# A change to a kernel

A Trainium2 kernel in raw Bass. Each change is traced through the code before it is run; then its result is given, and at the end why.

## The inputs

From the reference program:

~~~python
D_MODEL = 1024
BATCH = 1
SEQ = 256
DEPTH = 1
N_META = 16
HEAD_DIM = 64
MIX_WIDTH = D_MODEL
W_A = MIX_WIDTH // 2
W_B = MIX_WIDTH - W_A
N_HEADS_A = W_A // HEAD_DIM
N_HEADS_B = W_B // HEAD_DIM
CONV_A_WIDTH = 3
CONV_B_WIDTH = 31
IN_PROJ_WIDTH = 3 * W_A + 2 * W_B
D_FF = ((8 * D_MODEL // 3 + 255) // 256) * 256
RMS_EPS = 1e-6
LN_EPS = 1e-5
DEPTH_2 = 2
BLOCK = 128
EPS = 1e-6
SB_HEADS = 8
SW_HEADS = 8
SW_KV_HEADS = 2
SW_GROUP = SW_HEADS // SW_KV_HEADS
WINDOW = 128
SB_WIDTH = SB_HEADS * HEAD_DIM
SW_Q_WIDTH = SW_HEADS * HEAD_DIM
SW_KV_WIDTH = SW_KV_HEADS * HEAD_DIM
EVEN_SPLITS = [SB_WIDTH, SB_WIDTH, SB_WIDTH, SW_Q_WIDTH, SW_KV_WIDTH, SW_KV_WIDTH]
EVEN_IN_WIDTH = sum(EVEN_SPLITS)
EVEN_OUT_WIDTH = SB_WIDTH + SW_Q_WIDTH
REL_BUCKETS = 32
REL_MAX_DIST = 128
MLA_HEADS = 16
MLA_NOPE_DIM = 64
MLA_ROPE_DIM = 32
MLA_V_DIM = 64
MLA_Q_RANK = 384
MLA_KV_RANK = 256
MLA_DOWN_WIDTH = MLA_Q_RANK + MLA_KV_RANK + MLA_ROPE_DIM
ROPE_THETA = 10000.0
def setup_inputs(seed=0):
    out = dict(first_inputs(seed))
    for name, value in second_inputs(seed + 1).items():
        if name != "x":
            out[name + "_2"] = value
    return out
def setup_inputs(seed=0):
    import zlib
    import numpy as np
    out = dict(_drawn_inputs(seed))
    spreads = {}
    factors = {'conv_b_bias': 2.803,
     'ln_b_bias': 5.278,
     'attn_norm_2': 6.967,
     'ffn_norm_2': 4.388,
     'even_sinks_2': 8.0,
     'mla_q_norm_2': 8.0,
     'mla_kv_norm_2': 8.0,
     'final_norm_2': 2.839}
    for name, (base, spread) in spreads.items():
        noise = np.random.default_rng([zlib.crc32(name.encode()), seed]).standard_normal(out[name].shape)
        drawn = base * np.exp(spread * noise) if base else spread * noise
        out[name] = __import__('jax').numpy.asarray(drawn.astype(out[name].dtype))
    for name, factor in factors.items():
        out[name] = (out[name] * factor).astype(out[name].dtype)
    return out
~~~

## The kernel

This version passes the check below. Parts that the changes do not touch are left out, as marked.

~~~python
from contextlib import ExitStack
import concourse.bass as bass
import concourse.mybir as mybir
import numpy as np
from concourse.alu_op_type import AluOpType as ALU
F32, F32R, I32 = mybir.dt.float32, mybir.dt.float32r, mybir.dt.int32
ACT = mybir.ActivationFunctionType
P = 128
D = 1024
KT = D // P
T = 256
NB = T // P
META = 16
TM = T + META
# ... lines 15 to 50 left out
C_ID, C_MSB, C_MLA, C_FR, C_SG, C_PAR, C_TRI, C_OH, C_NM = 0, 128, 384, 640, 641, 642, 644, 772, 1155
# ... lines 52 to 57 left out
N_EARLY = 8
# ... lines 59 to 68 left out
def constants():
    c = np.zeros((P, C_END), np.float32)
    i = np.arange(P)
    c[:, C_ID:C_ID + P] = i[:, None] == i[None, :]
# ... lines 73 to 91 left out
def build(nc, a, out):
    ctx = ExitStack()
    with ctx:
# ... lines 95 to 101 left out
        x0f = sb("x0", [P, 2 * KT * TM], F32R)
        x1f = sb("x1", [P, 2 * KT * T], F32R)
        xi = x0f[:, :].rearrange("p (k a t) -> p k a t", a=2, t=TM)
# ... lines 105 to 113 left out
        con = sb("con", [P, C_TRI])
# ... lines 115 to 117 left out
        oner = sb("oner", [P, P], F32R)
# ... lines 119 to 121 left out
        rB = sb("rB", [P, TM])
# ... lines 123 to 133 left out
        bank = [ctx.enter_context(nc.psum_tensor(f"bank{i}", [P, 512], F32)) for i in range(8)]
# ... lines 135 to 147 left out
        gstage = un[0:N_EARLY, 4480:4480 + P]
# ... lines 149 to 155 left out
        va_ = [un[:, TM * j:TM * (j + 1)] for j in range(8)]
        b1 = [un[:, 8 * TM + T * j:8 * TM + T * (j + 1)] for j in range(2)]
# ... lines 158 to 163 left out
        GP = PAD + TM
        gb = un[:, 3072:3072 + CT * GP].rearrange("p (c t) -> p c t", t=GP)
        U0 = 3072 + CT * GP
        ub = un[:, U0:U0 + CT * TM].rearrange("p (c t) -> p c t", t=TM)
        Z0 = U0 + CT * TM
# ... lines 169 to 179 left out
        ident = con[:, C_ID:C_ID + P]
        ones = oner[:, :].bitcast(F32)
# ... lines 182 to 188 left out
        id_landed, gain_landed = sem("id_landed"), sem("gain_landed")
        misc_landed, out_landed = sem("misc_landed"), sem("out_landed")
        S = {}
        def g(name):
            if name not in S:
                S[name] = sem(name)
            return S[name]
# ... lines 196 to 219 left out
        def _(sp):
# ... lines 221 to 228 left out
            for j in range(20):
                if j == R:
                    sp.dma_start(con[:, P:C_TRI], a["shapes"][:, P:C_TRI]).then_inc(con_landed, 16)
# ... lines 232 to 324 left out
                         w[:, 0:D].rearrange("p (k h c) -> p k h c", k=KT, h=4))]
            n = DK[j % 3] * P if name.startswith("down") else D
            return [(src[:, 0:n], w[:, 0:n])]
        def acc_tile(stage, j):
            if stage == "out":
                return bank[j // 2][:, T * (j % 2):T * (j % 2 + 1)]
            return bank[(TILE0[stage] + j) % 4][:, 0:T]
        def stick_banks(i):
            return ((bank[4], bank[5]), (bank[6], bank[0]), (bank[2], bank[3]))[i % 3]
        def score_banks(base, i):
            if base == 0:
                return (bank[2], bank[3]) if i % 2 else (bank[6], bank[0])
            return (bank[2], bank[3]) if i % 2 else (bank[4], bank[5])
        def turn_bank(base, n):
            return (bank[4], bank[5])[n % 2] if base == 0 else (bank[6], bank[0])[n % 2]
        def out_bank(b, half):
            return (bank[4], bank[5], bank[6], bank[(TILE0["down2"] + 4) % 4])[2 * half + b]
        def acc_bank(ph, m):
            return acc_tile(PHASE[ph], m)
        EARLY = {("mo", 0): 4, ("mo", 1): 5}
        def wide_bank(stage, j):
            return bank[EARLY.get((stage, j), (TILE0[stage] + j) % 4)]
        def halves(stage, j):
            return wide_bank(stage, j)[:, 0:T], wide_bank(stage, j)[:, T:2 * T]
        def qk_offset(n):
            return (QA + T * n, KA_ + T * (n - 4), QB + T * (n - 8))[n // 4]
        def value_views(dst, vi, b, slot, par, window):
            half = slice(HD * par, HD * (par + 1))
            if window:
                return dst[:, b, NH + par:NH + 4:2, half], vt[vi % 2][:, 0:2 * HD].rearrange("p (h c) -> p h c", c=HD)
            return (dst[:, b, slot + par:slot + 4:2, half],
                    vt[vi % 2].rearrange("p (h c) -> p h c", c=HD)[:, par:4:2, :])
        def latent_values(dst, s, b, par):
            half = slice(HD * par, HD * (par + 1))
            src = acc_tile("ukv", 4 * s + 2 + b).rearrange("p (h c) -> p h c", c=HD)[:, par:4:2, :]
            return dst[:, b, 4 * s + par:4 * s + 4:2, half], src
        def pair_ready(pair):
            n = 2 * pair + 2
            return (g("sb_pv_done"), n) if n <= NH else (g("sm_pv_done"), n - NH)
        def pair_dst(pair):
            if pair < NH:
                return x1h[:, pair, :], x1l[:, pair, :]
            return x0h[:, pair - NH, 0:T], x0l[:, pair - NH, 0:T]
        def latent(c):
            return ("mla_q_norm_2", c, "q", c) if c < 3 else ("mla_kv_norm_2", c - 3, "kv", c - 3)
        def rot_buf(r):
            return [un[:, 1536 + T * (2 * (r % 3) + j):1536 + T * (2 * (r % 3) + j + 1)] for j in range(2)]
        GLU_STEP = {3: 0, 5: 1, 8: 2, 11: 3}
        TAP_STEP = (6, 9, 12, 15)
        DIAG_STEP = {1: 0, 2: 0, 3: 0, 4: 1, 5: 1, 6: 1, 8: 2, 9: 2, 10: 2, 11: 3, 12: 3, 13: 3}
        DIAG_LO_STEP = {2: 0, 4: 1}
        LIM = 3.1415925
        C1 = 6.28125
        C2 = float(np.floor((2 * np.pi - C1) * 2.0 ** 22) / 2.0 ** 22)
        TWO_PI = (C1, C2, float(2 * np.pi - C1 - C2))
        @block.tensor
        def _(pe):
            def mm3(o, w, x, first, last):
                pe.matmul(o, w[0], x[0], start=first, stop=False, skip_group_check=True)
                pe.matmul(o, w[0], x[1], start=False, stop=False, skip_group_check=True)
                return pe.matmul(o, w[1], x[0], start=False, stop=last, skip_group_check=True)
            def mm3_pair(os, ws, xs, first, last):
                for w_, x_, start, stop in ((0, 0, first, False), (0, 1, False, False), (1, 0, False, last)):
                    out = [pe.matmul(o, w[w_], x[x_], start=start, stop=stop, skip_group_check=True)
                           for o, w, x in zip(os, ws, xs)]
                return out
            def mm2(o, w, x, first, last):
                if not first:
                    pe.matmul(o[:, 0:T], w[1], x[:, 0], start=False, stop=False, skip_group_check=True)
                ins = pe.matmul(o[:, 0:2 * T], w[0], x, start=first, stop=last, skip_group_check=True)
                if first:
# ... lines 396 to 404 stand in the diff
                return bank[t % 4][:, 0:n]
            def kt_outer(stage, x, ready, n=T, c0=0, bank_free=None, nt=2, after=None, upper=None):
                s, t = SLOT0[stage], TILE0[stage]
                if bank_free:
                    pe.wait_ge(bank_free[0], bank_free[1] - 4 + nt)
                pe.wait_ge(lo_done, s + nt)
                for k in range(KT):
                    if k == 0 and upper:
                        upper()
                        ws = [wt((s + j) % R, 0) for j in range(nt)]
                        os = [acc(t + j, 2 * T if stage in WIDE else n) for j in range(nt)]
                        for w_, o in zip(ws, os):
                            for part in range(2):
                                pe.matmul(o[:, 0:n], w_[part], x[:, 0, 0, c0:c0 + n], start=part == 0, stop=False,
                                          skip_group_check=True)
                        ready(0)
                        for w_, o in zip(ws, os):
                            pe.matmul(o[:, T:2 * T] if stage in WIDE else o, w_[0], x[:, 0, 1, c0:c0 + n], start=False,
                                      stop=False, skip_group_check=True)
                        continue
                    ready(k)
                    if after and k:
                        after(k - 1)
                    for j in range(nt):
                        if stage in WIDE:
                            ins = mm2(acc(t + j, 2 * T), wt((s + j) % R, k * P), x[:, k], k == 0, k == KT - 1)
                        else:
                            ins = mm3(acc(t + j, n), wt((s + j) % R, k * P),
                                      (x[:, k, 0, c0:c0 + n], x[:, k, 1, c0:c0 + n]), k == 0, k == KT - 1)
                        if k == KT - 1:
                            ins.then_inc(prod, 1)
                if after:
                    after(KT - 1)
            def square_sum(name):
                def add(k):
                    pe.wait_ge(g("sq_done"), SQ0[name] + k + 1)
                    for b in range(NB):
                        ins = pe.matmul(bank[6][:, b:b + 1], sq[:, k % 2, b * P:(b + 1) * P], onec[:, 0:1],
                                        start=k == 0 and b == 0, stop=k == KT - 1, skip_group_check=True)
                    ins.then_inc(g("stat_sum_done") if k == KT - 1 else g("sq_summed"), 1)
                return add
            def tile8(s, r, t, x, n=T, c0=0, wide=False, between=None):
                pe.wait_ge(lo_done, s + 1)
                for k in range(KT):
                    if between and k == 5:
                        between()
                    if wide:
                        ins = mm2(acc(t, 2 * T), wt(r, k * P), x[:, k], k == 0, k == KT - 1)
                    else:
                        ins = mm3(acc(t, n), wt(r, k * P), (x[:, k, 0, c0:c0 + n], x[:, k, 1, c0:c0 + n]),
                                  k == 0, k == KT - 1)
                ins.then_inc(prod, 1)
            def stat_sum(n):
                name, c = SUMS[n]
                direct = name in LAST_DIRECT
                pe.wait_ge(g("ssq_done"), SS0[name] + c - (3 if direct else 1))
                pe.wait_ge(g("rB_done"), n + 1)
                if n == 0:
                    pe.wait_ge(g("lnt_done"), CT)
                for b in range(NB):
                    ins = pe.matmul(bank[7][:, b:b + 1], ssq[:, b * P:(b + 1) * P], onec[:, 0:1],
                                    start=b == 0, stop=b == NB - 1 and not direct, skip_group_check=True)
                if direct:
                    for m in (c - 2, c - 1):
                        pe.wait_ge(g("sq_done"), SQ0[name] + m + 1)
                        for b in range(NB):
                            ins = pe.matmul(bank[7][:, b:b + 1], sq[:, m % 2, b * P:(b + 1) * P], onec[:, 0:1],
                                            start=False, stop=b == NB - 1 and m == c - 1, skip_group_check=True)
                ins.then_inc(g("stat_sum_done"), 1)
            def stat_rows(n):
                pe.wait_ge(g("rstd_done"), n + 3)
                for b in range(NB):
# ... lines 477 to 489 stand in the diff
            def late_constants():
                pe.wait_ge(cwb_landed, 16)
                pe.wait_ge(g("res_copied"), KT)
                pe.transpose(bank[5][:, 0:KB * CT], cstage[0:KB * CT, :], con[0:KB * CT, C_ID:C_ID + KB * CT]).then_inc(g("cwb_turned"), 1)
                pe.wait_ge(vec_landed, 16 * (len(VEC) - 1))
                n = N_VROWS - N_EARLY
                pe.transpose(bank[6][:, 0:n], vstage[0:n, :], con[0:n, C_ID:C_ID + n]).then_inc(g("vec_turned"), 1)
                pe.wait_ge(misc_landed, 16 * 4)
                pe.matmul(bank[4][0:NH, 0:JJ], tab[:, :], onehot, start=True, stop=True).then_inc(g("tab_turned"), 1)
            def in_free(j):
                if j < 8:
                    pe.wait_ge(g("glu_in"), j + 1)
                elif j < 16:
                    pe.wait_ge(g("ch_in"), j - 8 + 1)
                else:
                    pe.wait_ge(g("b_in"), j - 16 + 1)
            def taps(i):
                pe.wait_ge(g("glu_lo"), i + 1)
                pe.wait_ge(g("diag_hi"), TAPS_PE * (i + 1))
                if i < 2:
                    pe.wait_ge(g("diag_lo"), i + 1)
                else:
                    pe.wait_ge(g("diag_low"), TAPS_PE * (i - 1))
                o = bank[4 + i][:, 0:T]
                if i == 0:
                    pe.wait_ge(g("tab_copied"), 1)
                elif i == 1:
                    pe.wait_ge(g("cwb_copied"), 1)
                elif i == 2:
                    pe.wait_ge(g("vec_copied"), 1)
                if i == 3:
                    pe.wait_ge(g("rB_done"), 1)
                for q in range(TAPS_PE):
                    k = KB - TAPS_PE + q
                    d = (TAPS_PE * (i % 2) + q) * P
                    x = (g_hi[:, i % 2, k:k + T], g_lo[:, i % 2, k:k + T])
                    ins = mm3(o, (arh[:, d:d + P], arl[:, d:d + P]), x, q == 0, q == TAPS_PE - 1)
                ins.then_inc(g("taps_done"), 1)
            def ln_sums(p_):
                for b in range(NB):
                    for i in range(CT):
                        src = zb if p_ == 0 else zsq
                        ins = pe.matmul(bank[7][:, b:b + 1], src[:, i, b * P:(b + 1) * P], onec[:, 0:1],
                                        start=i == 0 and b == 0, stop=i == CT - 1, skip_group_check=True)
                ins.then_inc(g("ln_sum"), 1)
            def ln_rows(factors):
                for b in range(NB):
                    ins = pe.matmul(bank[7][:, b * P:(b + 1) * P], factors[b].broadcast_to([P, P]), ident, start=b == 0,
                                    stop=b == NB - 1, skip_group_check=True)
# ... lines 539 to 544 stand in the diff
                w_ = t1 - t0
                ins = pe.matmul(bank[7][:, t0:t1], rstd[0:w_, q:q + 1].broadcast_to([w_, P]), ident[0:w_, 0:w_],
# ... lines 547 to 557 stand in the diff
                    tile8(j, j % R, j, xi, TM, 0)
                if j in TAP_STEP:
                    taps(TAP_STEP.index(j))
                if j == 18:
                    pe.wait_ge(g("z_done"), CT)
                    ln_sums(0)
            def out_part(s):
                p_, late = s % 4, s // 4
                pe.wait_ge(lo_done, SLOT0["out"] + s + 1)
                if not late:
                    pe.wait_ge(g("b_in"), p_ + 1)
                for q in range(4):
                    k = 4 * late + q
                    pe.wait_ge(g("mixl_done"), k + 1)
                    for m in range(2):
                        ins = mm3(acc_tile("out", 2 * p_ + m), wt((SLOT0["out"] + s) % R, q * 2 * P + m * P),
                                  (x1h[:, k, :], x1l[:, k, :]), k == 0 and m == 0, k == KT - 1)
                ins.then_inc(prod, 1)
            out_part(0)
            pe.wait_ge(g("mean_done"), 1)
            ln_rows([st[:, 0, 3 + b:4 + b] for b in range(NB)])
            out_part(1)
            pe.wait_ge(g("zsq_done"), CT)
            pe.wait_ge(g("zc_done"), CT)
            ln_sums(1)
            out_part(2)
            pe.wait_ge(g("rstd_done"), 2)
            ln_rows([rstd[:, b:b + 1] for b in range(NB)])
            out_part(3)
            def evac_sem(ph):
                if PHASE[ph] in ("out", "down0"):
                    return g("sq_done"), SQ0["y0" if ph == 0 else "y1"]
                return g("res_done"), 8 * ph
            def early(stage, x, ready, k0, k1):
                s = SLOT0[stage]
                pe.wait_ge(lo_done, s + 2)
                for k in range(k0, k1):
                    ready(k)
                    for j in range(2):
                        ins = mm2(wide_bank(stage, j), wt((s + j) % R, k * P), x[:, k], k == 0, k == KT - 1)
                        if k == KT - 1:
                            ins.then_inc(prod, 1)
            def square_stage(ph, x, ready, bank_free, begun=0):
                stage = PHASE[ph]
                if begun:
                    early(stage, x, ready, begun, KT)
                else:
                    kt_outer(stage, x, ready, bank_free=bank_free)
                sm, c0 = evac_sem(ph)
                s0, t0 = SLOT0[stage], TILE0[stage]
                for j in range(2, 4):
                    pe.wait_ge(bank_free[0], bank_free[1] - 3 + j)
                    tile8(s0 + j, (s0 + j) % R, t0 + j, x, wide=True)
                for j in range(4, 8):
                    pe.wait_ge(sm, c0 + j - 3)
                    tile8(s0 + j, (s0 + j) % R, t0 + j, x, wide=True)
            def gu_body(f, i, x, j0=0, j1=4, between=None):
                s0, t0 = SLOT0[f"gu{f}"], TILE0[f"gu{f}"]
                for j in range(j0, j1):
                    if not (isinstance(i, int) and i == 0):
                        pe.wait_ge(g("halves_added"), 4 * i + (2 * FT * f + j - 3))
                    tile8(s0 + 4 * i + j, (s0 + j) % R, t0 + j, x, wide=f"gu{f}" in WIDE, between=between)
            def gate_up(f, x, ph, bank_free, n):
                if f == 0:
                    kt_outer("gu0", x, x_ready(ph), bank_free=bank_free, nt=3, after=square_sum("x0"), upper=x_upper(ph))
                else:
                    kt_outer(f"gu{f}", x, x_ready(ph), bank_free=bank_free, upper=x_upper(ph))
                    stat_sum(n)
                pe.wait_ge(bank_free[0], bank_free[1])
                if f == 0:
                    gu_body(f, 0, x, 3, between=lambda: stat_rows(n))
# ... lines 629 to 634 left out
            def down_stage(f):
# ... lines 636 to 638 left out
                def body(i, first):
                    for m in range(4):
                        if first:
# ... lines 642 to 644 left out
                        for c in range(3):
                            pe.wait_ge(lo_done, s0 + 12 * i + 3 * m + c + 1)
                            for k in range(DK[c]):
                                kk = DS[c] + k
                                if first and m == 0:
                                    pe.wait_ge(g("hl_done"), FT * f + kk + 1)
                                w_ = wt((s0 + 3 * m + c) % R, k * P)
                                if f"down{f}" in WIDE and not (f == 2 and not first and m == 3):
# ... lines 653 to 664 left out
            pe.wait_ge(g("mats_done"), 4)
            spin(11, bank[5][:, 0:T])
            stat_sum(0)
            spin(9, bank[5][:, 0:T])
            stat_rows(0)
            spin(14, bank[5][:, 0:T])
            gate_up(0, x0, 0, (g("sq_done"), SQ0["y0"] + 8), 1)
            down_stage(0)
            spin(7, bank[5][:, 0:T])
            stat_sum(2)
            spin(9, bank[5][:, 0:T])
            stat_rows(2)
            spin(14, bank[5][:, 0:T])
# ... lines 678 to 680 left out
            for j in range(3, 8):
# ... lines 682 to 685 left out
                tile8(s0 + j, (s0 + j) % R, t0 + j, X, between=(lambda: stat_rows(3)) if j == 3 else None)
            def values(j, stage_slot, t, x, kts, cols, first, last):
                s = stage_slot
                pe.wait_ge(lo_done, s + 1)
                for b in range(NB):
                    for q, k in enumerate(kts):
                        ins = mm3(bank[(t + b) % 4][:, 0:cols],
                                  (x[:, k, 0, b * P:(b + 1) * P], x[:, k, 1, b * P:(b + 1) * P]),
                                  wt(s % R, q * cols, cols), first and q == 0, last and q == len(kts) - 1)
                ins.then_inc(prod, 1)
            HALVES = ((0, HD), (HD, 2 * HD))
            def sb_scores(i):
# ... lines 698 to 709 left out
                for z in zs:
                    pe.matmul(z[:, P:T + P], identr[:, :], maskr[:, :].unsqueeze(1).broadcast_to([P, NB, P]),
                              start=False, stop=True, skip_group_check=True).then_inc(g("sb_scores_done"), 1)
            def sb_sums(h):
# ... lines 714 to 716 left out
                for x in parts:
                    pe.matmul(c[:, T:A4], trir[:, :], x[:, T:A4], start=False, stop=False, skip_group_check=True)
                for x in parts:
                    pe.matmul(c[:, P:T], trir[:, :], x[:, P:T], start=False, stop=False, skip_group_check=True)
                for x in parts:
                    ins = pe.matmul(c[:, T + P:A4], oner[:, :], x[:, P:T], start=False, stop=True, skip_group_check=True)
# ... lines 723 to 730 left out
            for j in range(5):
# ... lines 732 to 738 left out
                tile8(s0 + 12 + j, (s0 + 12 + j) % R, t0 + 12 + j, X)
# ... lines 740 to 749 left out
            pe.wait_ge(g("mats_done"), 4)
            def turn(n, base):
# ... lines 752 to 756 left out
                if base == 0:
                    spin(4, tb[:, 0:T])
# ... lines 759 to 783 left out
            for t in range(2 * NH + 2):
# ... lines 785 to 792 left out
                if 0 <= t - 3 < NH:
                    h = t - 3
                    if h == 0:
                        spin(8, bank[7][:, 0:T])
                        pe.wait_ge(g("v_lo"), 4)
                    weighted(h, h, [w_[:, h % 2, :] for w_ in (wph, wpl)], h, g("w_lo"), h + 1, g("sb_pv_done"))
                if 1 <= t <= NH:
                    if t == 1:
                        spin(5, bank[7][:, 0:T])
# ... lines 802 to 817 left out
            tile8(s0 + 2, (s0 + 2) % R, t0 + 2, X, between=lambda: stat_rows(SUM_I["x3"]))
            tile8(s0 + 3, (s0 + 3) % R, t0 + 3, X)
            stat_sum(SUM_I["q"])
            pe.wait_ge(g("c_in"), 1)
            tile8(s0 + 4, (s0 + 4) % R, t0 + 4, X, between=lambda: stat_rows(SUM_I["q"]))
# ... lines 823 to 886 left out
            spin(12, bank[6][:, 0:T])
# ... lines 888 to 986 left out
        def _(act):
            act.dma_start(con[:, 0:P], a["shapes"][:, 0:P]).then_inc(id_landed, 16)
            act.dma_start(xin[0:META, 0, :], a["meta_tokens"]).then_inc(x_landed, 16)
            act.dma_start(gstage, a["pre_mix_norm"].rearrange("l (c p) -> (l c) p", p=P)).then_inc(gain_landed, 16)
# ... lines 991 to 1038 left out
                    if ph == 0 and m == 0:
                        act.wait_ge(g("lnt_done"), CT)
                    if m < KT - 1:
                        square(f"y{ph}", m, b)
                else:
                    operand(ph, m, f"x{ph}")
            def square_steps(ph):
                for m in range(KT):
                    if ph > 0:
                        hi(SLOT0[PHASE[ph]] + m + 3)
                    phase_product(ph, m)
                    if ph == 0 and m in (0, 2, 4):
                        hi(SLOT0["gu0"] + m // 2)
            def post_norm(ph):
                for m in range(KT):
                    operand(ph, m, f"x{ph}")
            def down_steps(f):
                ph, s0 = 2 * f + 1, SLOT0[f"down{f}"]
                for m in range(KT):
                    for c in range(3):
                        hi(s0 + 3 * m + c + 3)
                    phase_product(ph, m)
                    if f == 0 and m in (2, 5):
                        act.wait_ge(g("angle_done"), 1 if m == 2 else 2)
                        dst = sinb if m == 2 else cosb
                        act.activation(dst[:, :], posf, ACT.Sin).then_inc(g("sin_done"), 1)
            def swiglu_steps(f, n):
                s0, e0 = SLOT0[f"gu{f}"], EV0[f"gu{f}"]
                def loop_hi(i, q):
                    s = s0 + q
                    if isinstance(i, int):
                        return hi(s + 4 * i)
                    act.wait_ge(ld[s % R], 16 * i + 16 * (s // R + 1))
                    act.wait_ge(prod, 4 * i + (e0 + q - R + 1))
                    act.copy(whi[:, s % R, 0:D], raw[:, s % R, 0:D]).then_inc(hi_done, 1)
                def silu(i, kk):
                    J = 2 * i + (FT * f + kk)
                    act.wait_ge(g("g1_done"), J + 1)
                    if not (isinstance(J, int) and J < 2):
                        act.wait_ge(g("sw_done"), J - 1)
                    act.activation(sl[kk], g1[kk], ACT.Silu).then_inc(g("silu_done"), 1)
                def hidden(i, kk):
                    J = 2 * i + (FT * f + kk)
                    act.wait_ge(g("sw_done"), J + 1)
                    dst = hid[:, 2 * i + kk, 0] if isinstance(i, int) else arf[:, bass.ds(i * (4 * T) + 2 * kk * T, T)]
                    act.copy(dst, pr[kk]).then_inc(g("hh_done"), 1)
                def half(i, j):
                    act.wait_ge(prod, 4 * i + (e0 + j + 1))
                    act.copy(tmp[j], halves(f"gu{f}", j)[1]).then_inc(g("half_copied"), 1)
                def body(i):
                    loop_hi(i, 3)
                    half(i, 0)
                    loop_hi(i, 4)
                    half(i, 1)
                    loop_hi(i, 5)
                    if isinstance(i, int) and i == 0:
                        factor(n, rB[:, 0:T])
                    silu(i, 0)
                    half(i, 2)
                    loop_hi(i, 6)
                    hidden(i, 0)
                    half(i, 3)
                    silu(i, 1)
                    hidden(i, 1)
                body(0)
                with act.Fori(1, FT // 2 - 1) as i:
                    body(i)
                body(FT // 2 - 1)
            def x_hi(k):
                act.wait_ge(g("x_turned"), k + 1)
# ... lines 1109 to 1117 stand in the diff
            hi(2)
            act.wait_ge(x_landed, 48)
            for q in range(3):
                n = META if q == 0 else P
                if q > 0:
                    act.wait_ge(g("ssx_done"), q)
                act.activation(un[0:n, 3072:3072 + D], xin[0:n, q, :], ACT.Square, accum_out=st[0:n, 0, q:q + 1]).then_inc(g("ssx_done"), 1)
            hi(3)
            act.wait_ge(g("stat_rows_done"), 1)
            act.copy(rB[:, :], bank[7][:, 0:TM]).then_inc(g("rB_done"), 1)
            act.wait_ge(g("cwb_copied"), 1)
            act.copy(cwr[:, :], cwb[:, (KB - TAPS_PE) * CT:KB * CT]).then_inc(g("cwr_done"), 1)
            def glu_hi(i):
                act.wait_ge(g("G_done"), i + 1)
                if i >= 2:
                    act.wait_ge(g("taps_done"), i - 1)
                act.copy(g_hi[:, i % 2, :], gb[:, i, :]).then_inc(g("glu_hi"), 1)
            def mix_hi(i):
                act.wait_ge(g("ya_done"), i + 1)
                act.copy(x1h[:, i, :], b1[i % 2]).then_inc(g("mixh_done"), 1)
            for j in range(20):
                if j >= 1:
                    hi(j + 3)
                if j < 8 and j % 2:
                    p_ = j // 2
                    act.wait_ge(g("glu_in"), j + 1)
                    if p_ >= 2:
                        act.wait_ge(g("G_done"), p_ - 1)
                    act.activation(va_[4 + p_ % 2], va_[2 + p_ % 2], ACT.Sigmoid).then_inc(g("sg_done"), 1)
                if j in GLU_STEP:
                    glu_hi(GLU_STEP[j])
                if j >= 16:
                    mix_hi(j - 16)
                if j == 5:
                    act.wait_ge(con_landed, 16)
                    act.wait_ge(g("tri_landed"), 16)
                    act.copy(trir[:, :], tri).then_inc(g("mats_done"), 1)
                    act.copy(identr[:, :], ident).then_inc(g("mats_done"), 1)
                    act.copy(maskr[:, :], con[:, C_MSB:C_MSB + P]).then_inc(g("mats_done"), 1)
                if j == 8:
                    act.preload_act_table_set("silu_and_others")
                if j in DIAG_STEP:
                    i = DIAG_STEP[j]
                    if i >= 2:
                        act.wait_ge(g("taps_done"), i - 1)
                    act.wait_ge(g("cwr_done"), 1)
                    n3 = TAPS_PE // 3
                    part = sum(DIAG_STEP.get(j_) == i for j_ in range(j))
                    for q in range(n3 * part, n3 * (part + 1)):
                        d, c_ = (TAPS_PE * (i % 2) + q) * P, q * CT + i
                        act.activation(arh[:, d:d + P], ident, ACT.Copy, scale=cwr[:, c_:c_ + 1].bitcast(F32)).then_inc(g("diag_hi"), 1)
                        if i >= 2:
                            act.wait_ge(g("cw_split"), 1)
                            act.activation(arl[:, d:d + P], ident, ACT.Copy, scale=cwl[:, c_:c_ + 1]).then_inc(g("diag_low"), 1)
            hi(23)
            for i in range(CT):
                act.wait_ge(g("zc_done"), i + 1)
                act.activation(zsq[:, i, :], zb[:, i, :], ACT.Square).then_inc(g("zsq_done"), 1)
            hi(24)
            hi(25)
            hi(26)
            for i in range(CT):
                act.wait_ge(g("lnt_done"), i + 1)
                act.activation(sy[:, i, :], zb[:, i, :], ACT.Silu, bias=col("ln_b_bias", i)).then_inc(g("sy_done"), 1)
                act.wait_ge(g("sy_done"), i + 1)
                act.copy(x1h[:, CT + i, :], sy[:, i, :]).then_inc(g("yb_hi"), 1)
            hi(27)
            square_steps(0)
            post_norm(0)
            swiglu_steps(0, 1)
# ... lines 1188 to 1334 left out
            def rot_hi(r):
                act.wait_ge(g("rot_done"), r + 1)
                if r == 0:
                    for par in range(2):
                        o = MKR + T * par
                        ins = act.activation(arh[:, o:o + T], rot_buf(0)[0], ACT.Copy, scale=con[:, C_PAR + par:C_PAR + par + 1])
# ... lines 1341 to 1387 left out
        def _(v):
# ... lines 1389 to 1488 left out
            def rope_table(which):
                if which == 0:
# ... lines 1491 to 1493 left out
                    v.tensor_scalar(ang, posf, con[:, C_FR:C_FR + 1], None, ALU.mult).then_inc(own, 1)
                    v.wait_ge(own, tick())
                else:
                    v.wait_ge(g("sin_done"), 1)
                    v.tensor_scalar(sinb[:, :], sinb[:, :], con[:, C_SG:C_SG + 1], None, ALU.mult).then_inc(own, 1)
# ... lines 1499 to 1529 left out
                    v.tensor_tensor(wlo[:, s % R, 0:D], raw[:, s % R, 0:D], whi[:, s % R, 0:D].bitcast(F32),
                                    ALU.subtract).then_inc(lo_done, 1)
                def added(i, j):
                    kk = j // 2
                    J = 2 * i + (FT * f + kk)
                    if not (isinstance(J, int) and J < 2):
                        v.wait_ge(g("silu_done") if j % 2 == 0 else g("sw_done"), J - 1)
                    v.wait_ge(g("half_copied"), 4 * i + (2 * FT * f + j + 1))
                    v.tensor_tensor((g1, u1)[j % 2][kk], bank[(t0 + j) % 4][:, 0:T], tmp[j], ALU.add).then_inc(g("halves_added"), 1)
                def scaled(i, j):
                    kk = j // 2
                    v.wait_ge(g("halves_added"), 4 * i + (2 * FT * f + j + 1))
                    v.tensor_tensor((g1, u1)[j % 2][kk], (g1, u1)[j % 2][kk], rB[:, 0:T],
                                    ALU.mult).then_inc(g("g1_done") if j % 2 == 0 else g("u1_done"), 1)
                def product(i, kk):
                    J = 2 * i + (FT * f + kk)
                    v.wait_ge(g("silu_done"), J + 1)
                    v.wait_ge(g("u1_done"), J + 1)
                    if not (isinstance(J, int) and J < 2):
                        v.wait_ge(g("hl_done"), J - 1)
                    v.tensor_tensor(pr[kk], u1[kk], sl[kk], ALU.mult).then_inc(g("sw_done"), 1)
                def hidden_lo(i, kk):
                    J = 2 * i + (FT * f + kk)
                    v.wait_ge(g("hh_done"), J + 1)
                    if isinstance(i, int):
                        dst, h_ = hid[:, 2 * i + kk, 1], hid[:, 2 * i + kk, 0]
                    else:
                        dst, h_ = (arf[:, bass.ds(i * (4 * T) + (2 * kk + a_) * T, T)] for a_ in (1, 0))
                    v.tensor_tensor(dst, pr[kk], h_.bitcast(F32), ALU.subtract).then_inc(g("hl_done"), 1)
                def body(i):
                    loop_lo(i, 3)
                    if isinstance(i, int) and i == 0:
                        variance(n)
                        added(i, 0)
                        loop_lo(i, 4)
                        added(i, 1)
                        loop_lo(i, 5)
                        v.wait_ge(g("rB_done"), n + 2)
                        scaled(i, 0)
                    else:
                        added(i, 0)
                        loop_lo(i, 4)
                        scaled(i, 0)
                        added(i, 1)
                        loop_lo(i, 5)
                    scaled(i, 1)
                    product(i, 0)
                    added(i, 2)
                    loop_lo(i, 6)
                    scaled(i, 2)
                    hidden_lo(i, 0)
                    added(i, 3)
                    scaled(i, 3)
                    product(i, 1)
                    hidden_lo(i, 1)
                body(0)
                with v.Fori(1, FT // 2 - 1) as i:
                    body(i)
                body(FT // 2 - 1)
            v.memset(oner[:, :].bitcast(F32), 1.0).then_inc(g("mats_done"), 1)
            v.memset(onec[:, :], 1.0).then_inc(own, 1)
            tick()
            v.memset(mhalf[:, :], -0.5).then_inc(own, 1)
            tick()
            v.memset(var[:, :], 1.0).then_inc(own, 1)
            n_var = tick()
            v.wait_ge(g("gain_turned"), 1)
            v.tensor_copy(vec[:, N_VROWS - N_EARLY:N_VROWS], bank[7][:, 256:256 + N_EARLY]).then_inc(g("gain_copied"), 1)
            def x_lo(k):
                v.wait_ge(g("xt_hi"), k + 1)
                v.scalar_tensor_tensor(xi[:, k, 1], bank[k][:, 0:TM], col("pre_mix_norm", k),
# ... lines 1601 to 1611 stand in the diff
            x_keep(2)
            x_keep(3)
            lo(2)
            for k in range(4, KT):
                x_keep(k)
            v.wait_ge(g("ssx_done"), 3)
            v.wait_ge(own, n_var)
            v.tensor_scalar(var[0:META, 0:1], st[0:META, 0, 0:1], 1.0 / D, RMS_EPS, ALU.mult, ALU.add).then_inc(own, 1)
            tick()
            v.tensor_scalar(var[:, 1:3], st[:, 0, 1:3], 1.0 / D, RMS_EPS, ALU.mult, ALU.add).then_inc(g("var_done"), 1)
            v.memset(gb[:, :, 0:PAD], 0.0).then_inc(own, 1)
            tick()
            lo(3)
            v.wait_ge(g("cwb_turned"), 1)
            v.tensor_copy(cwb, bank[5][:, 0:KB * CT]).then_inc(g("cwb_copied"), 1)
            v.wait_ge(g("vec_turned"), 1)
            v.tensor_copy(vec[:, 0:N_VROWS - N_EARLY], bank[6][:, 0:N_VROWS - N_EARLY]).then_inc(g("vec_copied"), 1)
            v.wait_ge(con_landed, 16)
            v.wait_ge(g("tab_turned"), 1)
            v.tensor_tensor(wtab, bank[4][0:NH, 0:JJ], negm_w, ALU.add).then_inc(g("tab_copied"), 1)
            v.wait_ge(g("cwr_done"), 1)
            v.tensor_tensor(cwl, cwb[:, (KB - TAPS_PE) * CT:KB * CT], cwr[:, :].bitcast(F32), ALU.subtract).then_inc(g("cw_split"), 1)
            def evacuate(j):
                if j < 2:
                    v.wait_ge(g("rB_done"), 1)
                v.wait_ge(prod, ev("in", j))
                p_, q = (j // 2) % 4, j % 2
                src, factors, n = bank[j % 4], rB[:, 0:TM], TM
                if j < 8:
                    if p_ >= 2:
                        v.wait_ge(g("G_done"), p_ - 1)
                    dst, done = va_[2 * q + p_ % 2], g("glu_in")
                elif j < 16:
                    if p_ >= 2:
                        v.wait_ge(g("U_done"), p_ - 1)
                    else:
                        v.wait_ge(g("G_done"), CT)
                    dst, done = va_[2 * q + p_ % 2], g("ch_in")
                else:
                    i = j - 16
                    if i >= 2:
                        v.wait_ge(g("mixl_done"), i - 1)
                    dst, done, factors, n = b1[i % 2], g("b_in"), rB[:, META:TM], T
                v.tensor_tensor(dst, src[:, 0:n], factors, ALU.mult).then_inc(done, 1)
            def glu(i):
                v.wait_ge(g("sg_done"), i + 1)
                v.tensor_tensor(gb[:, i, PAD:GP], va_[i % 2], va_[4 + i % 2], ALU.mult).then_inc(g("G_done"), 1)
            def glu_low(i):
                v.wait_ge(g("glu_hi"), i + 1)
                v.tensor_tensor(g_lo[:, i % 2, :], gb[:, i, :], g_hi[:, i % 2, :].bitcast(F32), ALU.subtract).then_inc(g("glu_lo"), 1)
            cwl3 = cwl.rearrange("p (q i) -> p q i", i=CT)
            def diagonals_lo(i):
                if i >= 2:
                    v.wait_ge(g("taps_done"), i - 1)
                d = TAPS_PE * (i % 2) * P
                v.tensor_tensor(arl[:, d:d + TAPS_PE * P].rearrange("p (q n) -> p q n", n=P),
                                ident.unsqueeze(1).broadcast_to([P, TAPS_PE, P]),
                                cwl3[:, :, i:i + 1].broadcast_to([P, TAPS_PE, P]), ALU.mult).then_inc(g("diag_lo"), 1)
            KV_ = KB - TAPS_PE
            last = [0, 0]
            def tap(i, k):
                w_ = cwb[:, k * CT + i:k * CT + i + 1]
                x = gb[:, i, k:k + T]
                dst = zb[:, i, :] if k % 2 == 0 else sq[:, i % 2, :]
                if k == 0:
                    v.wait_ge(g("G_done"), i + 1)
                    if i == 0:
                        v.wait_ge(g("fbd_landed"), 16)
                    v.tensor_scalar(dst, x, w_, col("conv_b_bias", i), ALU.mult, ALU.add).then_inc(own, 1)
                elif k == 1:
# ... lines 1682 to 1838 left out
            def negated_scores(t, base):
# ... lines 1840 to 1843 left out
                for b, c0, c1 in ((0, 0, P), (1, P, A3)):
                    if base == 0:
                        bias, first = biasw[:, t, b * P + P - 1::-1], sinkn[:, t:t + 1]
                    else:
                        bias, first = con[:, C_MLA + (1 - b) * P:C_MLA + T], 3.0e38
                    z = score_banks(base, t // 2)[t % 2][:, T * b:T * b + c1 - c0]
                    v.tensor_tensor_reduce(at[t % 2][:, c0:c1], z, bias, -1.0, first,
# ... lines 1851 to 1905 left out
            def rot_lo(r):
                v.wait_ge(g("rp_hi"), r + 1)
                if r == 0:
                    for par in range(2):
                        o = MKR + T * par
                        ins = v.scalar_tensor_tensor(arl[:, o:o + T], rot_buf(0)[0], con[:, C_PAR + par:C_PAR + par + 1],
# ... lines 1912 to 2013 left out
~~~

## The check

Each version is built for the chip and then run in the instruction-level simulator with its race detector on. The run must end, and the outputs must be finite and agree with the reference within bounds. A version can fail by a data race, a semaphore race, a deadlock, NaN or inf, wrong values, a read of memory that it has not written, or a refusal by the build. The simulator fills memory that was never written with NaN and refuses most reads of bytes that still belong to an earlier tile.

## Change 1, to the kernel above

~~~diff
--- before.py
+++ after.py
@@ -396,9 +396,9 @@
                     ins = pe.matmul(o[:, 0:T], w[1], x[:, 0], start=False, stop=False, skip_group_check=True)
                 return ins
             spin_x = oner[:, :].unsqueeze(1).broadcast_to([P, NB, P])
-            def spin(n, o):
+            def spin(n, o, first=False):
                 for _ in range(n):
-                    pe.matmul(o, oner[:, :], spin_x, start=False, stop=False, skip_group_check=True)
+                    pe.matmul(o, oner[:, :], spin_x, start=first, stop=first, skip_group_check=True)
             def wt(r, c0, n=P):
                 return whi[:, r, c0:c0 + n], wlo[:, r, c0:c0 + n]
             def acc(t, n=T):
@@ -477,13 +477,18 @@
                     ins = pe.matmul(bank[7][:, b * P:(b + 1) * P], rstd[:, b:b + 1].broadcast_to([P, P]), ident,
                                     start=b == 0, stop=b == NB - 1, skip_group_check=True)
                 ins.then_inc(g("stat_rows_done"), 1)
+            pe.wait_ge(g("mats_done"), 1)
+            spin(30, bank[0][:, 0:T], True)
             pe.wait_ge(id_landed, 16)
-            pe.wait_ge(gain_landed, 16)
-            pe.transpose(bank[7][:, 256:256 + N_EARLY], gstage, con[0:N_EARLY, C_ID:C_ID + N_EARLY]).then_inc(g("gain_turned"), 1)
             pe.wait_ge(x_landed, 48)
             for k in range(KT):
+                if k == 1:
+                    pe.wait_ge(gain_landed, 16)
+                    pe.transpose(bank[7][:, 256:256 + N_EARLY], gstage, con[0:N_EARLY, C_ID:C_ID + N_EARLY]).then_inc(g("gain_turned"), 1)
                 if k == KT - 1:
                     pe.wait_ge(g("gain_copied"), 1)
+                else:
+                    spin(1, bank[k][:, 0:T], True)
                 pe.transpose(bank[k][:, 0:META], xin[0:META, 0, k * P:(k + 1) * P], con[0:META, C_ID:C_ID + META])
                 pe.transpose(bank[k][:, META:META + P], xin[:, 1, k * P:(k + 1) * P], ident)
                 pe.transpose(bank[k][:, META + P:TM], xin[:, 2, k * P:(k + 1) * P], ident).then_inc(g("x_turned"), 1)
@@ -539,6 +544,8 @@
                 ins.then_inc(g("ln_bcast"), 1)
             kt_outer("in", xi, lambda k: pe.wait_ge(g("xt_lo"), k + 1), TM, 0,
                      (g("res_copied"), 4), upper=lambda: pe.wait_ge(g("xt_hi"), 1))
+            pe.wait_ge(g("res_copied"), 3)
+            tile8(2, 2, 2, xi, TM, 0)
             pe.wait_ge(g("rstd_done"), 1)
             pe.wait_ge(g("res_copied"), KT)
             for q, (t0, t1) in enumerate(((0, META), (META, META + P), (META + P, TM))):
@@ -547,11 +554,9 @@
                                 start=q == 0, stop=q == 2, skip_group_check=True)
             ins.then_inc(g("stat_rows_done"), 1)
             late_constants()
-            for j in range(2, 20):
+            for j in range(3, 20):
                 if j >= 4:
                     in_free(j - 4)
-                else:
-                    pe.wait_ge(g("res_copied"), j + 1)
                 if j >= 16:
                     tile8(j, j % R, j, xi, T, META)
                 else:
@@ -1109,9 +1114,11 @@
                 act.activation(xi[:, k, 0], bank[k][:, 0:TM], ACT.Copy, scale=col("pre_mix_norm", k)).then_inc(g("xt_hi"), 1)
             act.preload_act_table_set("sigmoid_and_others")
             act.wait_ge(g("gain_copied"), 1)
-            for k in range(4):
-                x_hi(k)
+            x_hi(0)
+            x_hi(1)
             hi(0)
+            x_hi(2)
+            x_hi(3)
             hi(1)
             for k in range(4, KT):
                 x_hi(k)
@@ -1601,11 +1608,12 @@
                                        xi[:, k, 0].bitcast(F32), ALU.mult, ALU.subtract).then_inc(g("xt_lo"), 1)
             def x_keep(k):
                 v.tensor_copy(res[:, k, :], bank[k][:, META:TM]).then_inc(g("res_copied"), 1)
-            for k in range(4):
+            for k in range(2):
                 x_lo(k)
-            x_keep(0)
-            x_keep(1)
+                x_keep(k)
             lo(0)
+            x_lo(2)
+            x_lo(3)
             lo(1)
             for k in range(4, KT):
                 x_lo(k)
~~~

### Trace

1. The hunks, in order.
- Hunk 1: `spin` gains `first`, passed to `start` and `stop`; the default is False.
- Hunk 2 (PE): adds `wait_ge(mats_done, 1)` and 30 spins into `bank[0][:, 0:T]`; moves the `gain_landed` wait and the gain transpose (`bank[7][:, 256:264]`, `gain_turned`) into k == 1; adds one spin into `bank[k][:, 0:T]` for k = 0..6.
- Hunk 3 (PE): hoists `tile8(2, ...)` (bank 2, slot 2, `lo_done`, `prod`) above the `rstd_done` wait, behind `res_copied >= 3`.
- Hunk 4 (PE): the loop starts at j = 3; the `res_copied >= j+1` branch is removed.
- Hunk 5 (ACT): order becomes x_hi 0, 1, hi(0), x_hi 2, 3, hi(1).
- Hunk 6 (DVE): order becomes x_lo(0), x_keep(0), x_lo(1), x_keep(1), lo(0), x_lo(2), x_lo(3), lo(1).

2. Is `oner` written before the new spins read it? The writer is DVE's first instruction, `v.memset(oner[:, :].bitcast(F32), 1.0).then_inc(g("mats_done"), 1)`. The other three increments are ACT's copies of `trir`, `identr`, `maskr` at j == 5. Could one of those meet `mats_done >= 1`? At j = 1 ACT runs `act.wait_ge(g("glu_in"), j + 1)`, which needs DVE's `evacuate(1)`, behind `prod`, behind PE passing this wait. Earlier still, `x_hi(0)` waits on `x_turned`, raised by PE after the wait. Only the memset can bring the value to 1. The existing `mats_done >= 4` waits see the same four increments.

3. Are the spin operands legal? Stationary `oner` is [128, 128] F32R in SBUF, moving `spin_x` is [128, 2, 128], 256 columns; the output `bank[k][:, 0:256]` is 1024 bytes of fp32, inside one bank. With `start=True, stop=True` every spin is a complete group that overwrites, so the never-written banks 0..6 are not accumulated onto. Calls such as `spin(11, bank[5][:, 0:T])` keep both flags False, unchanged.

4. Do the spins spoil the transposes in the same bank? For k = 0: 31 spins write 128.0 in columns 0:256, then transposes write 0:16, 16:144, 144:272. The spin sets the written-bits of columns 0:256. The Trainium skill, PSUM — Partial Sum Buffer, says a matmul carrying the first flag clears the bank's bits and overwrites, and describes transposes packed in one bank as each carrying that flag; it states "never accumulates" only for 1- and 2-byte transposes. The calls here pass no start or stop argument, so each is a single-matmul group. Printed code tests this: `late_constants` transposes into `bank[5][:, 0:KB*CT]` and `bank[6][:, 0:n]`, over columns that the fp32 x transposes wrote before, bits set, and those constants come out right. The transposes overwrite the 128s, and together cover 0:272, more than the spin's 0:256. Order: the Trainium skill, TensorE: Matmul & The Clock Gate, states that matmuls start and end in program order, and a transpose is a matmul.

5. Do the spins collide with a reader? Spin k precedes the third transpose of k, which raises `x_turned` to k+1; `x_hi(k)` waits for `x_turned >= k + 1`. While spin 3 writes bank 3, ACT and DVE can read only banks 0..2 and bank 7. At k = 7 there is no spin, so bank 7 is touched by PE only after `gain_copied >= 1`. No spin shares a bank with a reader.

6. The moved gain transpose. It reads `gstage` after `gain_landed >= 16` and `con` after `id_landed >= 16`, which still stands above the loop. It writes `bank[7][:, 256:264]` at k = 1; DVE copies after `gain_turned`; k = 7 overwrites 144:272 after `gain_copied`. Cycle test: PE at k = 0 needs `id_landed`, `x_landed`; k = 1 needs a DMA issued at the top of ACT's stream; DVE's copy needs `gain_turned` only; ACT needs `gain_copied` then `x_turned`. The chain is acyclic.

7. The hoisted `tile8(2, 2, 2, xi, TM, 0)`. It writes `bank[2][:, 0:272]`. Prior readers of bank 2: `x_hi(2)`, `x_lo(2)`, `x_keep(2)`. `res_copied >= 3` covers `x_keep(2)`, the third increment in DVE order (0, 1, then `x_keep(2)` after the x_lo loop). `kt_outer` has waited `xt_lo >= 8`, covering all x_lo and, through `xt_hi`, all x_hi; `xi` is complete. `tile8` waits `lo_done >= 3` for slot 2. Does `lo(2)` depend on anything PE now delays? DVE runs `x_keep(2)`, `x_keep(3)`, `lo(2)`; ACT's `hi(2)` follows x_hi(7), before the squares. The bodies of `hi` and `lo` are left out; `loop_hi` waits `prod` for a slot reuse at distance R, and s = 2 is the first use if R ≥ 3, as `wt((s + j) % R, 0)` with nt = 3 in "gu0" implies. In the old order DVE's `var_done`, upstream of `rstd_done`, already came after `lo(2)`, so `lo(2)` cannot need `stat_rows_done`. `prod` still counts tiles 0, 1, 2, 3 in order.

8. The removed branch. It carried `res_copied >= 3` for j = 2 (now in hunk 3) and `res_copied >= 4` for j = 3. Before the loop PE executes `pe.wait_ge(g("res_copied"), KT)`, value 8, so bank 3 is free at j = 3. `evacuate(2)` skips the `rB_done` wait (`if j < 2`), but `evacuate(0)` has waited on it earlier in DVE's stream, so the earlier arrival of `prod` = 3 exposes nothing. TAP_STEP (6, 9, 12, 15) and j == 18 are unaffected by the new start.

9. ACT reorder. `hi(0)` now sits between x_hi(1) and x_hi(2); `hi_done` still counts 0, 1, 2 and `xt_hi` 1..8 in order. `lo(0)` on DVE needs `hi(0)`, which follows x_hi(1) and needs nothing from DVE beyond `gain_copied`. `lo(1)` needs `hi(1)`, after x_hi(3), needing `x_turned >= 4`. PE's transpose loop waits on neither `lo_done` nor `xt_lo`. No wait cycle forms.

10. DVE reorder: can `x_keep(k)`, which has no wait of its own, read a bank ACT is reading or PE is writing? `x_keep(0)` follows `x_lo(0)`, whose `xt_hi >= 1` wait means x_hi(0) completed, and thus `x_turned >= 1`. ACT is then on bank 1 or later. `x_keep(1)` follows `xt_hi >= 2` likewise. `x_keep(0)` reads bank 0 and writes `res`; `x_lo(0)` reads bank 0 and writes `xi`: no read-after-write between these neighbours.

11. Does PE overwrite banks 0 and 1 too early now that `res_copied` reaches 2 sooner? `kt_outer` waits `bank_free[1] - 4 + nt` = 4 − 4 + 2 = 2, and `lo_done >= 2`. `res_copied >= 2` covers x_keep(0), x_keep(1). The readers x_lo(0) and x_lo(1) are earlier in DVE's stream than `x_keep(1)` and `lo(1)`, the same relation the old order had, with their PSUM reads issued ahead on a strict-FIFO queue; x_hi(1) is covered by DVE's `xt_hi >= 2` wait before x_keep(1). The `upper` matmuls read `xi[:, 0, 0]` after `xt_hi >= 1`, and part 1 after `ready(0)`. Nothing in `kt_outer` touches banks 2..7. DVE reaches `lo(1)` after x_lo(3) without waiting on PE's matmuls, so `lo_done >= 2` is reachable.

12. Weighing. No fault follows from the printed lines. The semaphore suspicion on `mats_done >= 1` closes because ACT's increments lie behind `x_turned`. The riskiest new access is the spin filling `bank[k][:, 0:T]` ahead of the fp32 transposes; it is closed by the transposes overwriting 0:272, as `pe.transpose(bank[5][:, 0:KB * CT], ...)` does over written columns. Next is the hoisted write to bank 2, closed by `pe.wait_ge(g("res_copied"), 3)`. The version is expected to pass.

Verdict before the run: it passes the check (chance of passing: 85 in 100).

### Result

The version passed the check. It also gave the right result on a Trainium2 chip.

## Why change 1 passed

A near version failed with a data race:

~~~text
PsumBankConflict: PSUM bank conflict (core 0): Activation READ(bank0) and the earlier DVE READ(bank0) both use PSUM bank 0, partitions 0-31, and nothing orders them: the earlier instruction is DVE instruction #6 and engine Activation is only synchronized with DVE instructions through #5.
Prior Instruction I-7949 : DVE TensorCopy wait:S[x_turned]>=1 out=[dt.float32@res_set:[[2048, 128], [1, 256]]] in=[dt.float32@bank0_set+16:[[512, 128], [1, 256]]]  update:S[res_copied]++1
[cut]
~~~

From that version to this one:

~~~diff
--- before.py
+++ after.py
@@ -1609,10 +1609,7 @@
             def x_keep(k):
                 v.tensor_copy(res[:, k, :], bank[k][:, META:TM]).then_inc(g("res_copied"), 1)
-            def x_keep_first(k):
-                v.wait_ge(g("x_turned"), k + 1)
+            for k in range(2):
+                x_lo(k)
                 x_keep(k)
-            for k in range(2):
-                x_keep_first(k)
-                x_lo(k)
             lo(0)
             x_lo(2)
~~~

The easiest place to break was DVE's `x_keep(k)`, which reads `bank[k][:, META:TM]` with no wait of its own while ACT's `x_hi(k)` reads the same bank. In this version `x_lo(k)` comes first, and its `v.wait_ge(g("xt_hi"), k + 1)` holds DVE until `x_hi(k)` has completed. That wait orders ACT's read before both DVE reads of bank k.

The near version ran `x_keep_first(k)` ahead of `x_lo(k)`, guarded only by `x_turned >= k + 1`. `x_hi(k)` waits for the same value, so both engines were released onto bank 0 together. The message shows this: the DVE TensorCopy with `wait:S[x_turned]>=1`, reading `bank0_set+16` for 256 columns (16:272), against an Activation read of bank0. That read is `x_hi(0)`: the message has Activation synchronized with DVE only through #5, the instruction just before the copy, and in the printed DVE stream that is the gain copy whose `gain_copied` ACT waits on just before `x_hi(0)`.

The deciding rule is that two engines may not access one bank × quadrant unordered, reads against reads included. It comes from the Trainium skill, PSUM — Partial Sum Buffer, and the message agrees. The near version on a chip: not run.

The other new accesses hold by printed lines. `mats_done >= 1` can be met only by the `oner` memset, each spin precedes its bank's `x_turned` increment, and `res_copied >= 3` frees bank 2 for the hoisted `tile8`.

The trace in hindsight. Step 10 decided it: `x_keep(k)` behind the `xt_hi >= k + 1` wait of `x_lo(k)` is exactly the order the near version lost. Step 12 ranked the spins and the hoisted tile as riskier and did not name this place.

Two clauses overstate. Step 5 says PE touches bank 7 only after `gain_copied >= 1`; that holds for the k = 7 transposes, while the gain transpose writes `bank[7][:, 256:264]` earlier, at k = 1, as step 6 states. Step 4 says the bits are set under the `late_constants` transposes; that holds only in the case it rules out, because a third x transpose carrying the first flag clears the bits of columns 0:144.

Step 4 rested on a guess about the transpose's default flags, supported by `late_constants`; the right result in the simulator and on the chip settles that the 128.0 values are overwritten. Steps 7 and 9 rested on the left-out bodies of `hi` and `lo` and on R ≥ 3; the run ending settles that no cycle forms.

To carry over. When reordering ACT and DVE reads of the same PSUM bank × quadrant, check that one engine's read is ordered after the other's completion (here by a wait on its semaphore); both waiting on the producer's semaphore alone leaves a read-against-read bank conflict.
